# A change to a kernel

A Trainium2 kernel in raw Bass. Each change is traced through the code before it is run; then its result is given, and at the end why.

## The inputs

From the reference program:

~~~python
D_MODEL = 1024
BATCH = 1
SEQ = 512
DEPTH = 2
HEAD_DIM = 64
N_TOK_HEADS = 12
N_KV_HEADS = 3
GQA_GROUP = N_TOK_HEADS // N_KV_HEADS
N_MEM_HEADS = 4
N_MEM = 256
Q_W = N_TOK_HEADS * HEAD_DIM
KV_W = N_KV_HEADS * HEAD_DIM
QM_W = N_MEM_HEADS * HEAD_DIM
IN_W = Q_W + 2 * KV_W + QM_W
MIX_WIDTH = Q_W + QM_W
D_FF = -(-8 * D_MODEL // (3 * 256)) * 256
N_MIXERS = 3
BLOCK = 128
A_RADIUS = 128
C_GROUPS = ((128, 1), (512, 4), (2048, 16))
ROPE_THETA = 500000.0
ROPE_DIMS = HEAD_DIM // 4
AXIAL_THETA = 10000.0
GRID_W = 64
EPS = 1e-6
N_A = (DEPTH + 2) // N_MIXERS
N_B = (DEPTH + 1) // N_MIXERS
ATTN_SCALE = HEAD_DIM ** -0.5
DEPTH_2 = 1
RW_HEADS = 8
RW_HEAD_DIM = 64
RW_DIM = RW_HEADS * RW_HEAD_DIM
W_LORA = 64
A_LORA = 64
G_LORA = 128
GN_EPS = 64e-5
MLA_HEADS = 8
QK_NOPE = 64
QK_ROPE = 32
V_HEAD = 64
Q_LORA = 384
KV_LORA = 256
ROPE_THETA_2 = 10000.0
Q_BLOCK = 128
N_GROUPS = 4
EXPERTS_PER_GROUP = 8
N_EXPERTS = N_GROUPS * EXPERTS_PER_GROUP
TOP_K = 2
D_EXPERT = 256
def setup_inputs(seed=0):
    out = dict(first_inputs(seed))
    for name, value in second_inputs(seed + 1).items():
        if name != "x":
            out[name + "_2"] = value
    return out
def setup_inputs(seed=0):
    import zlib
    import numpy as np
    out = dict(_drawn_inputs(seed))
    spreads = {}
    factors = {'mem_norm_g': 2.865,
     'attn_sink': 8.0,
     'qk_norm_g': 7.762,
     'g_ffn_post': 2.87,
     'mix_norm_g_2': 5.446,
     'rw_w_up_2': 27.824,
     'rw_a0_2': 5.454,
     'rw_k_k_2': 24.824,
     'rw_k_a_2': 3.383,
     'rw_gn_w_2': 46.59,
     'rw_gn_b_2': 55.077,
     'mla_g_qa_2': 8.0,
     'mla_g_kva_2': 7.623,
     'ffn_norm_g_2': 14.521,
     'moe_b_group_2': 38.606,
     'moe_b_router_2': 44.701,
     'final_norm_g_2': 7.788}
    for name, (base, spread) in spreads.items():
        noise = np.random.default_rng([zlib.crc32(name.encode()), seed]).standard_normal(out[name].shape)
        drawn = base * np.exp(spread * noise) if base else spread * noise
        out[name] = __import__('jax').numpy.asarray(drawn.astype(out[name].dtype))
    for name, factor in factors.items():
        out[name] = (out[name] * factor).astype(out[name].dtype)
    return out
~~~

## The kernel

This version passes the check below. Parts that the changes do not touch are left out, as marked.

~~~python
from contextlib import ExitStack, nullcontext
import numpy as np
import concourse.bass as bass
from concourse import mybir
F32 = mybir.dt.float32
I32 = mybir.dt.int32
F32R = mybir.dt.float32r
U32 = mybir.dt.uint32
ALU = mybir.AluOpType
ACT = mybir.ActivationFunctionType
AX = mybir.AxisListType.X
P = 128
NT = 4
# ... lines 14 to 49 left out
    up = lambda n: (sc // (2 * n) == tc // (2 * n)) & (sc % (2 * n) < n) & (tc % (2 * n) >= n)
# ... lines 51 to 85 left out
    last = None
# ... lines 87 to 90 left out
    def up(self, *name):
        self.n += self.step
        self.at[name] = self.n
        self.by.last = (self.sem, self.n)
        return self.sem, self.step
# ... lines 96 to 98 left out
def build(nc, I, out, hn_scr, y_scr, x_scr, consts):
    with ExitStack() as ctx:
# ... lines 101 to 104 left out
        pe, vec, act, pool, queue = [Order() for _ in range(5)]
# ... lines 106 to 154 left out
        GR = place("GR", U0 + 20480, P)[0:103, :]
# ... lines 156 to 169 left out
        def bank(e, key, by, step, of=allb):
            b = of.ids[of.n % len(of.ids)]
            of.n += 1
            if freed[b] is not None:
                e.wait_ge(*freed[b][0][freed[b][1]])
            freed[b] = (by, step)
            key = key if isinstance(key, tuple) else (key,)
            assert key not in seat or not Mark.counting, key
            seat[key] = b
            return ps[b]
# ... lines 180 to 186 left out
        def tr(e, o, i):
            n = i.shape[0]
            return e.transpose(o, i, ident[0:n, 0:n])
        def p_unread(e, n, of=allb):
            b = of.ids[of.n % len(of.ids)]
            if freed[b] is not None:
                e.wait_ge(*freed[b][0][freed[b][1]])
            for _ in range(n):
                mm(e, ps[b][:, 0:P], ident, ident, True, True)
# ... lines 196 to 231 left out
        MKV = lambda l: 23 * l
        QKVJ = lambda l, c: 23 * l + 1 + c
# ... lines 234 to 238 left out
        d_const, d_mem, d_gain, d_small, d_first = [mark(n, queue, 16) for n in (
# ... lines 240 to 244 left out
        slot_done = {}
        T16J = [QKVJ(l, 2) for l in range(2)]
        def slot(j):
            return T16f if j in T16J else SL[j % 3][0]
        def load(e, j):
            if j in T16J:
                if j == T16J[1]:
# ... lines 252 to 254 left out
            if j >= 3:
                m, step = slot_done.get(j - 3, (d_ring[0], j - 3))
# ... lines 257 to 259 left out
        def loaded(e, j):
            e.wait_ge(*(d_t16 if j in T16J else d_ring[j % 3])[j])
# ... lines 262 to 276 left out
        p_norm, v_norm = mark("norm_turned", pe), mark("norm_step", vec)
# ... lines 278 to 285 left out
        def v_norm_scaled(e, tag, i):
# ... lines 287 to 289 left out
            e.tensor_scalar(ms, ms, eps6, None, ALU.add).then_inc(*v_norm.up(tag, "ms", i))
            e.wait_ge(*g_pow[tag, i])
            e.tensor_scalar(scr(i), src(i), rs, None, ALU.mult).then_inc(*v_norm.up(tag, "h", i))
        def v_norm_turned(e, tag, i):
            src, nt, D_, scr, g, dst = NORMS[tag]
            for k0 in range(0, D_ // P, 4):
                n = min(4, D_ // P - k0)
                iv = k4(held(tag, i, k0)[:, 0:n * P])
                e.wait_ge(*p_norm[tag, i, k0])
                e.tensor_tensor(dst[:, k0:k0 + n, i * P:(i + 1) * P], iv, g[:, k0:k0 + n].unsqueeze(2).broadcast_to((P, n, P)),
                                ALU.mult).then_inc(*v_norm.up(tag, "out", i, k0))
# ... lines 301 to 309 left out
        def p_norm_tile(e, tag, i):
            src, nt, D_, scr, g, dst = NORMS[tag]
            e.wait_ge(*v_norm[tag, "h", i])
            for k0 in range(0, D_ // P, 4):
                n = min(4, D_ // P - k0)
                bk = bank(e, (tag, i, k0), v_norm, (tag, "out", i, k0))
                for k in range(n):
                    t = tr(e, bk[:, k * P:k * P + P], scr(i)[:, (k0 + k) * P:(k0 + k + 1) * P])
                t.then_inc(*p_norm.up(tag, i, k0))
# ... lines 319 to 334 left out
        def v_take(e, j, n, start=0):
            e.wait_ge(*d_ring[j % 3][j])
            if j in wh_before:
                m, step = slot_done.get(wh_before[j], (d_ring[0], 0))
# ... lines 339 to 347 left out
        def p_mkv_bank(e, l, i, between=lambda k: None):
            loaded(e, MKV(l))
            w = slot_w(512)(slot(MKV(l)))
            bk = bank(e, ("mkv", l, i), a_mkv, ("vm", l, i))
            for k in range(8):
                between(k)
                t = mm(e, bk, MEMT[:, k, i * P:(i + 1) * P], w[:, k, :], k == 0, k == 7)
            t.then_inc(*p_mkv.up("mkv", l, i))
            slot_done[MKV(l)] = (p_mkv, ("mkv", l, 1))
        def a_mkv_bank(e, l, i):
            e.wait_ge(*p_mkv["mkv", l, i])
            bk = held("mkv", l, i)
            e.activation(KM[:, i, :], bk[:, 0:256], ACT.Copy).then_inc(*a_mkv.up("km", l, i))
            e.activation(VM[:, i, :], bk[:, 256:512], ACT.Copy).then_inc(*a_mkv.up("vm", l, i))
        def v_mkv_split(e, l, i, hp):
            e.wait_ge(*a_mkv["km", l, i])
            if (i, hp) != (0, 0):
                e.wait_ge(*p_mkv["kms", l, i if hp else 0, 1 - hp])
            kk = KM[:, i, 128 * hp:128 * hp + 128].rearrange("p (h d) -> p h d", h=2)
            o4 = KMH.rearrange("p (v h r d) -> p v h r d", v=2, h=2, r=2)
            for r in range(2):
                e.tensor_scalar(o4[:, 0, :, r, :].bitcast(I32), kk.bitcast(I32), -4096, None,
                                ALU.bitwise_and).then_inc(*v_mkv.up("hi", l, i, hp, r))
            e.wait_ge(*vec.last)
            for r in range(2):
                e.tensor_tensor(o4[:, 1, :, r, :], kk, o4[:, 0, :, r, :], ALU.subtract).then_inc(
                    *(v_mkv.up("split", l, i, hp) if r else v_mkv.up("lo", l, i, hp)))
        def p_mkv_turn(e, l, i, hp):
            bk = bank(e, ("kms", l, i, hp), a_mkv, ("kms", l, i, hp))
            e.wait_ge(*v_mkv["split", l, i, hp])
            for x in range(4):
                t = tr(e, bk[:, x * P:(x + 1) * P], KMH[:, x * P:(x + 1) * P])
# ... lines 380 to 384 left out
        p_qkv, v_qkv, a_qkv = mark("qkv_bank", pe), mark("qkv_step", vec), mark("qkv_moved", act)
# ... lines 386 to 391 left out
        moved = lambda l, i, c: (a_qkv if on_act(l, i, c) else v_qkv)["out", l, i, c]
        WQ1 = [both(f"WQ1{a}", U0 + c, 1024) for a, c in enumerate((20608, 21632, 22656, 13824))]
        WQ2 = both("WQ2", U0 + 16384, 3072)
        turned_rows = lambda i: lambda ap: ap[:, :, i * P:(i + 1) * P]
        def qkv_halves(c, k):
            if c == 1:
                a = 512 * k
                return WQ1[k // 2][1][:, a % 1024:a % 1024 + 512], SL[QKVJ(0, 1) % 3][1][:, a:a + 512]
            return WQ2[1][:, 384 * k:384 * k + 384], T16r[:, 384 * k:384 * k + 384]
        def v_qkv_half(e, c, a):
            ws = slice(1024 * a, 1024 * a + 1024)
            if a == 0:
                loaded(e, QKVJ(0, c))
            if c == 1:
                v_split(e, WQ1[a], tuple(t[:, ws] for t in SL[QKVJ(0, 1) % 3]), lambda ap: ap, "q", c, a)
            else:
                v_split(e, tuple(t[:, ws] for t in WQ2), (T16f[:, ws], T16r[:, ws]), lambda ap: ap, "q", c, a)
        def a_qkv_half(e, c, a):
            a_split(e, tuple(t[:, 1024 * a:1024 * a + 1024] for t in WQ2) if c == 2 else WQ1[a], lambda ap: ap, "q", c, a)
        def v_x_half(e, i):
            hi, raw = k4(XSC[:, i]), turned_rows(i)(HT)
            e.wait_ge(*p_norm["x", i, 4])
            e.tensor_scalar(hi.bitcast(I32), raw.bitcast(I32), -4096, None, ALU.bitwise_and).then_inc(*v_half.up("x", i, "mask"))
            e.wait_ge(*vec.last)
            e.wait_ge(*p_qkv["qkv", 0, i, 0])
            e.tensor_tensor(turned_rows(i)(k3(HTr)), raw, hi, ALU.subtract).then_inc(*v_half.up("x", i))
        def a_x_half(e, i):
            a_split(e, (XSC[:, i], i4(XSCr)[:, i]), lambda ap: ap, "x", i)
        def p_qkv_bank(e, l, i, c):
            c0, n = CHUNKS[c]
            bk = bank(e, ("qkv", l, i, c), a_qkv if on_act(l, i, c) else v_qkv, ("out", l, i, c))
            if l == 0 and c:
                e.wait_ge(*a_half["x", i])
                for k in range(8):
                    if i == 0:
                        e.wait_ge(*a_half["q", c, k // 2 if c == 1 else (384 * k + 383) // 1024])
                    x = (k4(i4(XSCr)[:, i])[:, k, :], turned_rows(i)(k3(HTr))[:, k, :])
                    t = mm3(e, bk[:, 0:n], x, qkv_halves(c, k), k == 0, k == 7)
            else:
                w = slot_w(n)(slot(QKVJ(l, c)))
                for k in range(8):
                    t = mm(e, bk[:, 0:n], HT[:, k, i * P:(i + 1) * P], w[:, k, :], k == 0, k == 7)
            t.then_inc(*p_qkv.up("qkv", l, i, c))
        def p_qkv_first(e):
            p_norm_tile(e, "x", 0)
            p_norm_tile(e, "x", 1)
            loaded(e, QKVJ(0, 0))
            for i in range(NT):
                e.wait_ge(*v_norm["x", "out", i, 4])
                p_qkv_bank(e, 0, i, 0)
                if i < 2:
                    p_norm_tile(e, "x", i + 2)
            for i in range(2):
                p_norm_tile(e, "mem", i)
            for i in range(NT):
# ... lines 447 to 464 stand in the diff
                    a_qkv_half(e, 1, a)
                a_qkv_bank(e, 0, i, 0)
                if i == 0:
                    for x in range(2):
                        a_x_half(e, x)
            for i in range(2, NT):
                a_x_half(e, i)
            for a in range(3):
                a_qkv_half(e, 2, a)
            for i in range(0, NT, 2):
                a_qkv_bank(e, 0, i, 1)
            a_mkv_bank(e, 0, 0)
# ... lines 477 to 484 stand in the diff
                v_norm_scaled(e, "mem", i)
            for i in range(1, NT, 2):
                for a in range(i - 1, i + 1):
                    v_qkv_half(e, 1, a)
                v_qkv_bank(e, 0, i, 0)
                for x in range(i - 1, i + 1):
                    v_x_half(e, x)
            for i in range(2):
                v_norm_turned(e, "mem", i)
            e.wait_ge(*vec.last)
            for a in range(3):
# ... lines 496 to 504 stand in the diff
            e.tensor_scalar(nsink, sink, -1.0, None, ALU.mult).then_inc(*v_qkv.up("nsink"))
# ... lines 506 to 541 stand in the diff
            for i in range(NT):
                v_head_norm(e, i)
                if i == 0:
                    v_mkv_split(e, 1, 0, 1)
                e.wait_ge(*vec.last)
                v_prepare(e, 1, 0, i)
        def a_qkv_bank(e, l, i, c):
            c0, n = CHUNKS[c]
            e.wait_ge(*p_qkv["qkv", l, i, c])
            e.activation(QKV[:, i, c0:c0 + n], held("qkv", l, i, c)[:, 0:n], ACT.Copy).then_inc(*a_qkv.up("out", l, i, c))
        def v_qkv_bank(e, l, i, c):
            c0, n = CHUNKS[c]
            e.wait_ge(*p_qkv["qkv", l, i, c])
            e.tensor_copy(QKV[:, i, c0:c0 + n], held("qkv", l, i, c)[:, 0:n]).then_inc(*v_qkv.up("out", l, i, c))
        def v_rotate(e, m, dst1, dst2, x1, x2, c, s, t1, t2, *name):
            e.wait_ge(*vec.last)
            e.tensor_tensor(t1, x1, s, ALU.mult).then_inc(*m.up(*name, 1))
            e.tensor_tensor(t2, x2, s, ALU.mult).then_inc(*m.up(*name, 2))
            e.wait_ge(*vec.last)
            e.tensor_tensor(dst1, x1, c, ALU.mult).then_inc(*m.up(*name, 3))
            e.tensor_tensor(dst2, x2, c, ALU.mult).then_inc(*m.up(*name, 4))
            e.wait_ge(*vec.last)
            e.tensor_tensor(dst1, dst1, t2, ALU.subtract).then_inc(*m.up(*name, 5))
# ... lines 565 to 571 stand in the diff
            x1, x2 = H15[:, :, :, 0:8], H15[:, :, :, 8:16]
            cb = k_("cosp").rearrange("p (i c) -> p i c", i=NT).unsqueeze(2).broadcast_to((P, NT, 15, 8))
            sb_ = k_("sinp").rearrange("p (i c) -> p i c", i=NT).unsqueeze(2).broadcast_to((P, NT, 15, 8))
            v_rotate(e, v_qkv, x1, x2, x1, x2, cb, sb_, TM[:, 0:480].rearrange("p (i h c) -> p i h c", i=NT, c=8),
                     TM[:, 480:960].rearrange("p (i h c) -> p i h c", i=NT, c=8), "ready", 0)
        def v_head_norm(e, i):
# ... lines 578 to 584 stand in the diff
            e.tensor_reduce(ms, sq, AX, ALU.add).then_inc(*v_qkv.up("sum", i))
            e.wait_ge(*vec.last)
            e.tensor_scalar(ms, ms, 1 / 64.0, eps6, ALU.mult, ALU.add).then_inc(*v_qkv.up("mean", i))
            e.wait_ge(*a_qkv["root", i])
            e.reciprocal(rs, ms).then_inc(*v_qkv.up("rs", i))
            e.wait_ge(*vec.last)
            e.tensor_tensor(H, H, rs.unsqueeze(2).broadcast_to((P, 15, 64)), ALU.mult).then_inc(*v_qkv.up("h", i))
            e.wait_ge(*vec.last)
            e.tensor_tensor(H[:, 0:12, :], H[:, 0:12, :], qkg[:, 0:64].unsqueeze(1).broadcast_to((P, 12, 64)),
                            ALU.mult).then_inc(*v_qkv.up("hq", i))
            e.tensor_tensor(H[:, 12:15, :], H[:, 12:15, :], qkg[:, 64:128].unsqueeze(1).broadcast_to((P, 3, 64)),
                            ALU.mult).then_inc(*v_qkv.up("hk", i))
            G5 = QKV[:, i, 0:960].rearrange("p (h a b c) -> p h a b c", a=2, b=2, c=16)
            cx = k_("cosx").rearrange("p (i a c) -> p i a c", i=NT, a=2)[:, i]
            sx = k_("sinx").rearrange("p (i a c) -> p i a c", i=NT, a=2)[:, i]
            v_rotate(e, v_qkv, G5[:, :, :, 0, :], G5[:, :, :, 1, :], G5[:, :, :, 0, :], G5[:, :, :, 1, :],
                     cx.unsqueeze(1).broadcast_to((P, 15, 2, 16)), sx.unsqueeze(1).broadcast_to((P, 15, 2, 16)),
                     TM[:, 32:512].rearrange("p (h a c) -> p h a c", a=2, c=16),
                     TM[:, 512:992].rearrange("p (h a c) -> p h a c", a=2, c=16), "ready", 1, i)
        def a_head_root(e, i):
            ms = TM[:, 0:15]
            e.wait_ge(*v_qkv["mean", i])
            e.activation(ms, ms, ACT.Sqrt).then_inc(*a_qkv.up("root", i))
        p_att, v_att, a_att = mark("att_bank", pe), mark("att_step", vec), mark("att_moved", act)
        AST = [[small(4) for _ in range(5)] for _ in range(2)]
        PTB = T16f.rearrange("p (b k n) -> p b k n", b=2, k=4)
        PTC = at("PTC", 24064, 2048).rearrange("p (k n) -> p k n", k=4)
        def unit(l, g, i):
            u = dict(name=(l, g, i), b=i % 2, scale=SCALE, mask=None, sink=None)
            qs, gb = slice(i * P, (i + 1) * P), g % 2
            if l == 2:
                n = (i + 1) * P
                u.update(n=n, scale=float(MSCALE), mask=k_("causal")[:, 512 - n:512], pt=PTC, o=YMT[:, 2 * g:2 * g + 2, qs],
                         qk=lambda h: [(QTh[0:96, h, qs], KTh[0:96, h, 0:n])],
                         pv=lambda h, k: VV[:, k, 4 * g + h, :], own=True)
                return u
            u.update(pt=PTB[:, u["b"]], o=HT[:, 2 * g:2 * g + 2, qs])
            if g == 3:
                u.update(n=256, qk=lambda h: [(QST[:, gb, h, qs], KMS[:, v, h, :]) for v in range(2)],
                         pv=lambda h, k: VM[:, k, 64 * h:64 * h + 64], own=True)
                return u
            k0, k1 = (max(0, i - 1), min(4, i + 2)) if l == 0 else (0, 4)
            ks = slice(k0 * P, k1 * P)
            u.update(n=(k1 - k0) * P, qk=lambda h: [(QST[:, gb, h, qs], KST[:, gb, v, ks]) for v in range(2)],
                     pv=lambda h, k: QKV[:, k0 + k, 960 + 64 * g:1024 + 64 * g], own=False)
            if l == 0:
                off = 128 if k0 == i else 0
                u.update(sink=slice(4 * g, 4 * g + 4), mask=k_("band")[:, off:off + u["n"]])
            return u
        def order_of(l, g=None):
            return [(l, g_, i) for g_ in (range(4) if g is None else (g,)) for i in range(4)]
        def before(units, n, gap):
            return units[n - gap] if n >= gap else None
        def p_scores(e, u):
# ... lines 639 to 686 left out
        def p_turns(e, u):
            e.wait_ge(*a_att["exp", u["name"], 3])
            for k in range(u["n"] // P):
                bk = bank(e, ("t", u["name"], k), v_att if on_vec(k) else a_att, ("pt", u["name"], k))
                for x, h in enumerate((0, 2, 1, 3)):
                    t = tr(e, bk[:, x * P:(x + 1) * P], PB[:, u["b"], h, k * P:(k + 1) * P])
# ... lines 693 to 710 left out
                e.wait_ge(*p_att["pv", old])
            for k in range(u["n"] // P):
                if not on_vec(k):
                    e.wait_ge(*turned(u, k))
                    e.activation(u["pt"][:, k, :], held("t", u["name"], k), ACT.Copy).then_inc(*a_att.up("pt", u["name"], k))
        def v_turns(e, u, old):
            if old and u["n"] > P:
                e.wait_ge(*p_att["pv", old])
            for k in range(u["n"] // P):
                if on_vec(k):
                    e.wait_ge(*turned(u, k))
                    e.tensor_copy(u["pt"][:, k, :], held("t", u["name"], k)).then_inc(*v_att.up("pt", u["name"], k))
        def p_values(e, u):
            bk = bank(e, ("o", u["name"]), v_att, ("o", u["name"]))
            nk = u["n"] // P
            for k in range(nk):
                if not u["own"]:
                    e.wait_ge(*(v_att if on_vec(k) else a_att)["pt", u["name"], k])
                    for r in range(2):
                        t = mm(e, bk[64 * r:64 * r + 64, 0:256], u["pv"](0, k), u["pt"][:, k, 256 * r:256 * r + 256],
                               k == 0, k == nk - 1)
            if u["own"]:
                for h in range(4):
                    r, m = h % 2, h // 2
                    for k in range(nk):
                        if h == 0:
                            e.wait_ge(*(v_att if on_vec(k) else a_att)["pt", u["name"], k])
                        t = mm(e, bk[64 * r:64 * r + 64, m * P:(m + 1) * P], u["pv"](h, k),
                               u["pt"][:, k, (2 * r + m) * P:(2 * r + m + 1) * P], k == 0, k == nk - 1)
            t.then_inc(*p_att.up("pv", u["name"]))
        def v_out(e, u):
            e.wait_ge(*p_att["pv", u["name"]])
            e.wait_ge(*a_att["r", u["name"]])
            two = lambda ap: ap[:, 0:256].rearrange("p (m q) -> p m q", m=2)
            e.tensor_tensor(u["o"], two(held("o", u["name"])), two(RDEN), ALU.mult).then_inc(*v_att.up("o", u["name"]))
        evac_q = lambda l, g, i: ("q", l, g, i)
        def p_prepare(e, l, g, i):
            hl = HL[i % 2]
            bk = bank(e, ("q", l, g, i), a_att, ("q", l, g, i))
            e.wait_ge(*v_att["ql", l, g, i])
            for h in range(4):
                t = tr(e, bk[:, h * P:(h + 1) * P], hl[:, h * P:(h + 1) * P])
            t.then_inc(*p_att.up("q", l, g, i))
            if g < 3:
                bk = bank(e, ("k", l, g, i), a_att, ("k", l, g, i))
                e.wait_ge(*v_att["kl", l, g, i])
                for v in range(2):
                    t = tr(e, bk[:, v * P:(v + 1) * P], hl[:, 512 + v * P:640 + v * P])
                t.then_inc(*p_att.up("k", l, g, i))
        def hl_before(l, g, i):
            if i >= 2:
                return p_att[("k" if g < 3 else "q"), l, g, i - 2]
            return p_att["k", l, g - 1, i + 2] if g else None
# ... lines 764 to 769 stand in the diff
                e.wait_ge(*hl_before(l, g, i))
            e.tensor_scalar(o4[:, :, 0, :].bitcast(I32), q4.bitcast(I32), -4096, None, ALU.bitwise_and).then_inc(
                *v_att.up("qh", l, g, i))
            e.wait_ge(*vec.last)
            e.tensor_tensor(o4[:, :, 1, :], q4, o4[:, :, 0, :], ALU.subtract).then_inc(*v_att.up("ql", l, g, i))
            if g < 3:
                k2 = QKV[:, i, 768 + 64 * g:832 + 64 * g].unsqueeze(1).broadcast_to((P, 2, 64))
                kv = hl[:, 512:768].rearrange("p (v r d) -> p v r d", v=2, r=2)
                e.tensor_scalar(kv[:, 0].bitcast(I32), k2.bitcast(I32), -4096, None, ALU.bitwise_and).then_inc(
                    *v_att.up("kh", l, g, i))
                e.wait_ge(*vec.last)
                e.tensor_tensor(kv[:, 1], k2, kv[:, 0], ALU.subtract).then_inc(*v_att.up("kl", l, g, i))
        def a_prepare(e, l, g, i):
            gb = g % 2
            if g >= 2:
                e.wait_ge(*p_att["s", (l, g - 2, 3), 3])
            e.wait_ge(*p_att["q", l, g, i])
            e.activation(QST[:, gb, :, i * P:(i + 1) * P], held("q", l, g, i).rearrange("p (h q) -> p h q", h=4),
                         ACT.Copy).then_inc(*a_att.up("q", l, g, i))
            if g < 3:
                e.wait_ge(*p_att["k", l, g, i])
                e.activation(KST[:, gb, :, i * P:(i + 1) * P], held("k", l, g, i)[:, 0:256].rearrange(
                    "p (v q) -> p v q", v=2), ACT.Copy).then_inc(*a_att.up("k", l, g, i))
        def prepared_before(n):
            g = n // 4
            return [(g + 1, i) for i in ((0,), (1,) if g else (0, 1), (2, 3), ())[n % 4]] if g < 3 else []
        MEM_AT = {3: (1, 0), 6: (1, 1)}
        def made_ready(e, l, n, prepare, memory):
            for g, i in prepared_before(n):
                prepare(e, l, g, i)
            if n in MEM_AT:
                memory(e, l, *MEM_AT[n])
        def p_attention(e, l, names):
# ... lines 803 to 811 stand in the diff
                if n + 2 < len(us):
                    if l < 2:
                        made_ready(e, l, n + 2, p_prepare, p_mkv_turn)
                        if (n + 2) % 4 == 0:
                            g = (n + 2) // 4
                            e.wait_ge(*a_att["k" if g < 3 else "q", l, g, 3])
                            if g == 3:
                                e.wait_ge(*a_mkv["kms", l, 1, 1])
                    p_scores(e, us[n + 2])
                p_values(e, u)
        def v_attention(e, l, names, beside=lambda n: None):
            us = [unit(*n) for n in names]
            ahead = 1 if l == 2 else 2
            for n in range(ahead):
                v_maxima(e, us[n], None)
                if l < 2:
                    made_ready(e, l, n + 1, v_prepare, v_mkv_split)
            for n, u in enumerate(us):
                v_divide(e, u)
                if ahead == 1 and n + 1 < len(us):
                    v_maxima(e, us[n + 1], before(names, n + 1, 2))
                if n:
                    v_out(e, us[n - 1])
                v_turns(e, u, before(names, n, 1 if l == 2 else 2))
                if ahead == 2 and n + 2 < len(us):
                    v_maxima(e, us[n + 2], before(names, n + 2, 2))
                if n + 3 < len(us) and l < 2:
                    made_ready(e, l, n + 3, v_prepare, v_mkv_split)
                beside(n)
            v_out(e, us[-1])
        def a_attention(e, l, names, beside=lambda n: None):
# ... lines 843 to 848 stand in the diff
                    a_exps(e, us[n + 1], before(names, n + 1, 2))
                a_turns(e, u, before(names, n, 1 if l == 2 else 2))
                a_divisors(e, u, before(names, n, 1))
                if n + 2 < len(us) and l < 2:
                    made_ready(e, l, n + 2, a_prepare, a_mkv_turn)
                beside(n)
        p_post, v_post, a_post = mark("post_bank", pe), mark("post_step", vec), mark("post_squared", act)
        MS_H, MS, RS, MS2, RS2 = small(8), small(4), small(4), small(4), small(4)
        OB = [place(f"OB{i}", U0 + 8192 + i * D, D) for i in range(NT)]
        XS = [place(f"XS{i}", U0 + 4096 + i * D, D) for i in range(NT)]
        JB, WT = place("JB", U0 + 12288, D), place("WT", U0 + 18432, D)
        ZH, ZL = both("ZH", U0 + 7168, 4096), both("ZL", U0 + 11264, 4096)
        POST = {}
        for l in range(2):
            POST["wo", l] = dict(o=lambda i: OB[i], junk=lambda i: JB, scr=lambda i: XS[i], g=gcol("g_ffn_pre", l),
                                 split=((T16f, T16r), (HTf, HTr)))
            POST["dn", l] = dict(o=lambda i: T16[:, i], junk=lambda i: T16[:, i], scr=lambda i: PB2 if i % 2 else WT,
                                 g=gcol("g_mix_pre", 1) if l == 0 else gcol("mix_norm_g_2"),
                                 split=(ZH, ZL) if l else None)
        def p_post_turn(e, tag, i, of=allb):
            scr = POST[tag]["scr"](i)
            for q in range(2):
                bk = bank(e, (tag, "T", i, q), v_post, (*tag, "out", i, q), of)
                e.wait_ge(*v_post[(*tag, "normed", i)])
                for k in range(4):
                    t = tr(e, bk[:, k * P:k * P + P], scr[:, (4 * q + k) * P:(4 * q + k + 1) * P])
                t.then_inc(*p_post.up(*tag, "T", i, q))
        def a_post_half(e, tag, h, i):
            junk = POST[tag]["junk"](i)
            e.wait_ge(*p_post[(*tag, "bank", h, i)])
            e.wait_ge(*act.last)
            e.activation(junk[:, 512 * h:512 * h + 512], held(*tag, h, i), ACT.Square, scale=1 / 32.0,
                         accum_out=MS_H[:, 4 * h + i:4 * h + i + 1]).then_inc(*a_post.up(*tag, "half", h, i))
        def v_post_half(e, tag, h, i):
            c = slice(512 * h, 512 * h + 512)
            e.wait_ge(*a_post[(*tag, "half", h, i)])
            e.tensor_tensor(POST[tag]["o"](i)[:, c], held(*tag, h, i), ROW[:, c], ALU.mult).then_inc(
                *v_post.up(*tag, "half", h, i))
        def v_post_out(e, tag, i, q):
            g = POST[tag]["g"]
            e.wait_ge(*p_post[(*tag, "T", i, q)])
            e.tensor_tensor(HT[:, 4 * q:4 * q + 4, i * P:(i + 1) * P], k4(held(tag, "T", i, q)),
                            g[:, 4 * q:4 * q + 4].unsqueeze(2).broadcast_to((P, 4, P)), ALU.mult).then_inc(
                *v_post.up(*tag, "out", i, q))
        tile_of = lambda i: lambda ap: k3(ap)[:, :, i * P:(i + 1) * P]
        def v_post_high(e, tag, i):
            hi, lo = POST[tag]["split"]
            e.tensor_scalar(tile_of(i)(hi[0]).bitcast(I32), tile_of(i)(HTf).bitcast(I32), -4096, None,
                            ALU.bitwise_and).then_inc(*v_half.up(*tag, i, "mask"))
        def v_post_low(e, tag, i):
            hi, lo = POST[tag]["split"]
            e.tensor_tensor(tile_of(i)(lo[1]), tile_of(i)(HTf), tile_of(i)(hi[0]), ALU.subtract).then_inc(
                *v_half.up(*tag, i))
        def v_post_step(e, tag, i, mean_beside=lambda: None, square_beside=lambda: None):
# ... lines 903 to 960 left out
        def p_wo(e, l):
# ... lines 962 to 983 left out
            for h in range(2):
                slot_done[WOJ(l, h)] = (p_post, (*tag, "bank", h, 3))
# ... lines 986 to 1060 left out
        def p_gate_up(e, l):
# ... lines 1062 to 1072 left out
            slot_done[GUJ(l, 0)] = (p_gu, (l, 0, 1, 1))
            for c in range(1, 11):
# ... lines 1075 to 1077 left out
                slot_done[GUJ(l, c)] = (p_gu, (l, c, 1, 1))
# ... lines 1079 to 1106 left out
        def p_down(e, l):
# ... lines 1108 to 1117 left out
            for n in range(4):
# ... lines 1119 to 1134 left out
                slot_done[DNJ(l, n)] = (p_post, (*tag, "part", n, 3))
            for n in (4, 5):
                slot_done[DNJ(l, n)] = (p_post, (*tag, "bank", n - 4, 3))
# ... lines 1138 to 1148 left out
            if l == 0:
                p_mkv_bank(e, 1, 0, lambda k: p_post_turn(e, tag, 2) if k == 2 else None)
# ... lines 1151 to 1218 left out
        def p_columns(e):
# ... lines 1220 to 1223 left out
            slot_done[ZJ[0]] = (p_z, ("z", 13))
            halved(e, ("dn", 1), 3)
            for s4, (c0, nc_) in enumerate(ZC):
                if s4 == 0:
                    continue
                if s4 == 1:
# ... lines 1230 to 1233 left out
                    slot_done[ZJ[1]] = (p_z, ("z", c0 + nc_ - 1))
# ... lines 1235 to 1241 left out
                slot_done[ZJ[s4]] = (p_z, ("z", c0 + nc_ - 1))
# ... lines 1243 to 1344 left out
        def p_rows(e, j):
# ... lines 1346 to 1357 left out
            if j == 0:
                p_unread(e, 10, sideb)
# ... lines 1360 to 1489 left out
        def p_front(e, j):
# ... lines 1491 to 1493 left out
            if j == 0:
                p_unread(e, 6, mainb)
# ... lines 1496 to 1514 left out
            for x, src in enumerate((lambda m: v_[:, m * P:(m + 1) * P], lambda m: KH[:, m * P:(m + 1) * P],
                                     lambda m: BH[:, m * P:(m + 1) * P], lambda m: ARt[:, m, 0:128])):
                bk = bank(e, ("T", j, x), a_rw, ("T", j, x), mainb)
                for m in range(4):
                    t = tr(e, bk[:, m * P:(m + 1) * P], src(m))
# ... lines 1520 to 1575 left out
        def p_middle(e, j):
            GM, Vt = GMS[j % 2], VT[j % 2]
            if j == 0:
                p_unread(e, 8, mainb)
# ... lines 1580 to 1799 left out
        def v_angles(e):
# ... lines 1801 to 1804 left out
            e.wait_ge(*d_small["all"])
# ... lines 1806 to 1842 left out
        def p_latent(e, other):
            for name, j_, n, x in (("cq", CQJ, 384, 0), ("ck", CKJ, 288, 0)):
# ... lines 1845 to 1856 left out
                slot_done[j_] = (p_la, (name, 3))
# ... lines 1858 to 1860 left out
            for i in range(NT):
                e.wait_ge(*v_norm["qd", "out", i, 0])
# ... lines 1863 to 1868 left out
            slot_done[QUJ] = (p_la, ("qu", 3, 1))
            loaded(e, KVJ)
            w = slot_w(1024, 0, 2)(slot(KVJ))
            for i in range(NT):
                e.wait_ge(*v_norm["kd", "out", i, 0])
# ... lines 1874 to 1878 left out
            slot_done[KVJ] = (p_la, ("kv", 3, 1))
            for g in range(2):
                for s, src in ((0, QS), (1, KF)):
                    for h in range(4):
# ... lines 1883 to 1886 left out
                        for i in range(4):
                            t = tr(e, bk[0:96, i * P:(i + 1) * P], src[:, i, 4 * g + h, :])
                        t.then_inc(*p_la.up("hT", g, s, h))
                if g == 0:
                    p_unread(e, 12)
# ... lines 1892 to 2010 left out
        def p_branches(e):
            hh = (k3(GX[1]), k3(HTr))
            for q in range(4):
# ... lines 2014 to 2024 left out
                slot_done[BRJ(q)] = (p_ga, ("br", q, 1, 1))
# ... lines 2026 to 2036 left out
                slot_done[GTJ(q)] = (p_ga, ("ga", q, 1, 1))
# ... lines 2038 to 2080 left out
        def p_hn_turn(e, i):
            for q in range(2):
                bk = bank(e, ("hn", i, q), v_ou, ("h", i, q))
                e.wait_ge(*v_ou["hn", i])
                for k in range(4):
                    t = tr(e, bk[:, k * P:k * P + P], HN[i][:, (4 * q + k) * P:(4 * q + k + 1) * P])
# ... lines 2087 to 2094 left out
        def p_out(e):
            for h in range(2):
# ... lines 2097 to 2111 left out
                slot_done[OUTJ(h)] = (p_ou, ("ou", h, 3))
            p_logits(e, 2)
            p_hn_turn(e, 3)
            p_unread(e, 10)
            p_logits(e, 3)
        def v_out_stage(e):
            e.wait_ge(*d_small["all"])
# ... lines 2119 to 2222 left out
        def p_router(e):
            p_unread(e, 13)
# ... lines 2225 to 2231 left out
            p_unread(e, 8)
            p_places(e, "idx", 0, 16, "unused")
            p_unread(e, 20)
# ... lines 2235 to 2434 left out
        def s_first_experts(e):
            m, step = slot_done.get(GTJ(3), (d_ring[0], 0))
# ... lines 2437 to 2478 left out
        def p_expert_x(e, n):
            xg = XG[par(n)]
            for hf in range(2):
                bk = bank(e, ("xT", n, hf), v_mo, ("xT", n, hf), of_block(n))
                e.wait_ge(*d_gat[par(n)][n])
                for k in range(4):
                    t = tr(e, bk[:, k * P:(k + 1) * P], xg.rearrange("p (q k) -> p k q", k=8)[:, 4 * hf + k, :])
# ... lines 2486 to 2559 left out
        def p_expert_down(e, n):
            a, aT = ACTB[n % 2], AT_[n % 2]
            if n == LAST - 1:
                p_unread(e, 8)
# ... lines 2564 to 2568 left out
            for k in range(2):
                t = tr(e, bk[:, k * P:(k + 1) * P], a.rearrange("p (q k) -> p k q", k=2)[:, k, :])
# ... lines 2571 to 2632 left out
        def experts(e, final, ends=(), **parts):
            blocks(e, 0, 16, **parts)
            e.wait_ge(*v_ro["eb"])
            e.wait_ge(*d_fill["all"])
# ... lines 2637 to 2711 left out
        def s_final(e):
            for i in range(NT):
                e.wait_ge(*v_fin["out", i])
                e.dma_start(out_v[:, i, :], X[:, i, :]).then_inc(*d_out[i].up("all"))
            for i in range(NT):
                e.wait_ge(*d_out[i]["all"])
# ... lines 2718 to 2721 left out
        def sync(e):
            for i in range(NT):
                e.dma_start(X[:, i], I["x"][0, i * P:(i + 1) * P, :]).then_inc(*d_x[i].up("all"))
            e.dma_start(C[:, 0:P], consts[:, 0:P]).then_inc(*d_first.up("ident"))
            rows, r0 = [], 0
            for name, l, n in GROWS:
# ... lines 2728 to 2731 left out
                rows.append((GR[r0:r0 + n, :], v))
                r0 += n
            for dst, v in rows[:2]:
                e.dma_start(dst, v).then_inc(*d_first.up("gains"))
            load(e, QKVJ(0, 0))
            e.dma_start(MEMI[:, 0:2, :], I["mem"][0].rearrange("(i p) d -> p i d", p=P)).then_inc(*d_mem.up("all"))
            load(e, MKV(0))
            load(e, QKVJ(0, 1))
            load(e, QKVJ(0, 2))
            e.dma_start(C[:, P:], consts[:, P:]).then_inc(*d_const.up("all"))
            for dst, v in rows[2:]:
                e.dma_start(dst, v).then_inc(*d_gain.up("all"))
            e.dma_start(sink, I["attn_sink"][0].partition_broadcast(P)).then_inc(*d_small.up("all"))
            e.dma_start(qkg, I["qk_norm_g"][0].rearrange("a d -> (a d)").partition_broadcast(P)).then_inc(*d_small.up("all"))
            e.dma_start(rb[:, 0:4], I["moe_b_group_2"][0].partition_broadcast(P)).then_inc(*d_small.up("all"))
            e.dma_start(rb[:, 4:36], I["moe_b_router_2"][0].partition_broadcast(P)).then_inc(*d_small.up("all"))
            e.dma_start(rw[:, :, 0:4], w3(I["moe_w_group_2"][0], 0, 8, 0, 4), allow_slow_non_contiguous=True).then_inc(
                *d_small.up("all"))
            e.dma_start(rw[:, :, 4:36], w3(I["moe_w_router_2"][0], 0, 8, 0, 32)).then_inc(*d_small.up("all"))
            e.dma_start(fg, I["ffn_norm_g_2"][0].rearrange("(p k) -> p k", k=8)).then_inc(*d_small.up("all"))
            e.dma_start(posi.bitcast(I32), I["positions_2"][0].rearrange("(i p) -> p i", p=P),
                        allow_slow_non_contiguous=True).then_inc(*d_small.up("all"))
# ... lines 2754 to 2756 left out
            for j in range(WOJ(0, 0), len(jobs)):
                load(e, j)
                if j in range(GUJ(0, 3), GUJ(0, 9)):
                    b = 4 * (j - GUJ(0, 3))
                    e.dma_start(y_scr[b * P:(b + 4) * P, :], I["x"][0]).then_inc(*d_fill.up("all"))
# ... lines 2762 to 2777 left out
        def tensor(e):
            e.wait_ge(*d_first["gains"])
            tr(e, bank(e, "gc", v_norm, ("gc",))[:, 0:16], GR[0:16]).then_inc(*p_norm.up("gc"))
# ... lines 2781 to 2789 left out
            slot_done[MISCJ] = (p_rw, ("gate", 3))
# ... lines 2791 to 2796 left out
        def vector(e):
            e.wait_ge(*p_norm["gc"])
            e.tensor_copy(GC[:, 0:16], held("gc")[:, 0:16]).then_inc(*v_norm.up("gc"))
# ... lines 2800 to 2816 left out
        def scalar(e):
            for i in range(NT):
                e.wait_ge(*d_x[i]["all"])
                a_norm_tile(e, "x", i)
            e.wait_ge(*d_mem["all"])
# ... lines 2822 to 2839 left out
        def gpsimd(e):
            e.memset(nhalf, -0.5).then_inc(*g_pow.up("half"))
            e.wait_ge(*g_pow["half"])
            def norm(tag):
                for i in range(NORMS[tag][1]):
                    g_root(e, NS[tag][0][:, i:i + 1], NS[tag][1][:, i:i + 1], v_norm[tag, "ms", i], tag, i)
# ... lines 2846 to 2858 left out
            e.wait_ge(*d_fill["all"])
# ... lines 2860 to 2906 left out
~~~

## The check

Each version is built for the chip and then run in the instruction-level simulator with its race detector on. The run must end, and the outputs must be finite and agree with the reference within bounds. A version can fail by a data race, a semaphore race, a deadlock, NaN or inf, wrong values, a read of memory that it has not written, or a refusal by the build. The simulator fills memory that was never written with NaN and refuses most reads of bytes that still belong to an earlier tile.

## Change 1, to the kernel above

~~~diff
--- before.py
+++ after.py
@@ -447,18 +447,17 @@
                 p_qkv_bank(e, 0, i, 1)
             e.wait_ge(*v_norm["mem", "out", 1, 4])
             p_mkv_bank(e, 0, 0)
+            e.wait_ge(*d_gain["all"])
+            tr(e, bank(e, "gains", v_norm, ("gains",))[:, 0:103], GR).then_inc(*p_norm.up("gains"))
             for i in range(NT):
                 p_qkv_bank(e, 0, i, 2)
                 if i % 2 == 0:
                     p_mkv_turn(e, 0, 0, i // 2)
+                if i:
+                    p_prepare(e, 0, 0, i - 1)
             for c in range(2):
                 slot_done[QKVJ(0, c)] = (p_qkv, ("qkv", 0, 3, c))
-            p_mkv_bank(e, 0, 1)
-            slot_done[T16J[0]] = slot_done[MKV(0)]
-            e.wait_ge(*d_gain["all"])
-            tr(e, bank(e, "gains", v_norm, ("gains",))[:, 0:103], GR).then_inc(*p_norm.up("gains"))
-            for i in range(NT):
-                p_prepare(e, 0, 0, i)
+            p_prepare(e, 0, 0, 3)
         def a_qkv_first(e):
             for i in range(0, NT, 2):
                 for a in range(i, i + 2):
@@ -477,8 +476,9 @@
             for i in (0, 2):
                 a_qkv_bank(e, 0, i, 2)
                 a_mkv_turn(e, 0, 0, i // 2)
-            a_mkv_bank(e, 0, 1)
-            for i in range(NT):
+                if i == 0:
+                    a_prepare(e, 0, 0, 0)
+            for i in range(1, NT):
                 a_prepare(e, 0, 0, i)
         def v_qkv_first(e):
             for i in range(2):
@@ -496,9 +496,6 @@
                 v_qkv_half(e, 2, a)
             for i in range(1, NT, 2):
                 v_qkv_bank(e, 0, i, 1)
-            for i in (1, 3):
-                v_mkv_split(e, 0, 0, i // 2)
-                v_qkv_bank(e, 0, i, 2)
             e.wait_ge(*d_const["all"])
             v_rope_first(e)
             e.wait_ge(*d_small["all"])
@@ -506,36 +503,45 @@
             e.wait_ge(*p_norm["gains"])
             e.tensor_copy(GC[:, 16:103], held("gains")[:, 16:103]).then_inc(*v_norm.up("gains"))
             e.wait_ge(*vec.last)
-            for i in range(NT):
+            for i in range(2):
                 v_prepare(e, 0, 0, i)
+            for i in (1, 3):
+                v_mkv_split(e, 0, 0, i // 2)
+                v_qkv_bank(e, 0, i, 2)
+                v_prepare(e, 0, 0, 2 + i // 2)
         def p_qkv_second(e):
             for i in range(NT):
                 e.wait_ge(*v_post["dn", 0, "out", i, 1])
-                for c in range(3):
+                for c in range(3 if i < 2 else 2):
                     if i == 0:
                         loaded(e, QKVJ(1, c))
                     p_qkv_bank(e, 1, i, c)
                 if i < 2:
                     p_mkv_turn(e, 1, 0, i)
-                if i:
-                    p_prepare(e, 1, 0, i - 1)
+                if i % 2:
+                    p_prepare(e, 1, 0, i // 2)
             for c in range(2):
                 slot_done[QKVJ(1, c)] = (p_qkv, ("qkv", 1, 3, c))
-            p_mkv_bank(e, 1, 1)
-            slot_done[T16J[1]] = slot_done[MKV(1)]
-            p_unread(e, 12)
-            p_prepare(e, 1, 0, 3)
+            for i in (2, 3):
+                p_qkv_bank(e, 1, i, 2)
+                p_prepare(e, 1, 0, i)
         def a_qkv_second(e):
             a_mkv_bank(e, 1, 0)
             for i in range(NT):
-                for c in range(3):
+                for c in range(2):
                     a_qkv_bank(e, 1, i, c)
                 if i < 2:
+                    a_head_root(e, i)
+                    a_qkv_bank(e, 1, i, 2)
                     a_mkv_turn(e, 1, 0, i)
-                if i:
-                    a_prepare(e, 1, 0, i - 1)
-                a_head_root(e, i)
-            a_mkv_bank(e, 1, 1)
+                if i == 2:
+                    a_head_root(e, 2)
+                if i % 2:
+                    a_prepare(e, 1, 0, i // 2)
+            a_qkv_bank(e, 1, 2, 2)
+            a_head_root(e, 3)
+            a_prepare(e, 1, 0, 2)
+            a_qkv_bank(e, 1, 3, 2)
             a_prepare(e, 1, 0, 3)
         def v_qkv_second(e):
             v_mkv_split(e, 1, 0, 0)
@@ -565,7 +571,7 @@
             e.tensor_tensor(dst2, dst2, t1, ALU.add).then_inc(*m.up(*name))
         def v_rope_first(e):
             for i in range(NT):
-                for c in range(3):
+                for c in range(2):
                     if on_act(0, i, c):
                         e.wait_ge(*a_qkv["out", 0, i, c])
             H15 = QKV[:, :, 0:960].rearrange("p i (h d) -> p i h d", d=64)
@@ -578,7 +584,7 @@
             H = QKV[:, i, 0:960].rearrange("p (h d) -> p h d", d=64)
             sq = PBf[:, 0:960].rearrange("p (h d) -> p h d", d=64)
             ms, rs = TM[:, 0:15], TM[:, 16:31]
-            e.wait_ge(*a_qkv["out", 1, i, 2])
+            e.wait_ge(*a_qkv["out", 1, i, 1])
             e.wait_ge(*vec.last)
             e.tensor_tensor(sq, H, H, ALU.mult).then_inc(*v_qkv.up("sq", i))
             e.wait_ge(*vec.last)
@@ -764,6 +770,8 @@
         def v_prepare(e, l, g, i):
             hl = HL[i % 2]
             c0 = 256 * g if g < 3 else 1152
+            if g == 3:
+                e.wait_ge(*moved(l, i, 2))
             q4 = QKV[:, i, c0:c0 + 256].rearrange("p (h d) -> p h d", h=4)
             o4 = hl[:, 0:512].rearrange("p (h v d) -> p h v d", h=4, v=2)
             if hl_before(l, g, i):
@@ -803,9 +811,13 @@
             us = [unit(*n) for n in names]
             for n in range(2):
                 if n and l < 2:
-                    p_unread(e, 8 - l)
+                    p_mkv_bank(e, l, 1)
+                    slot_done[T16J[l]] = slot_done[MKV(l)]
                     made_ready(e, l, n, p_prepare, p_mkv_turn)
                 p_scores(e, us[n])
+            if l < 2:
+                for i in range(NT):
+                    e.wait_ge(*moved(l, i, 2))
             for n, u in enumerate(us):
                 p_turns(e, u)
                 p_divisors(e, u)
@@ -843,6 +855,7 @@
             us = [unit(*n) for n in names]
             a_exps(e, us[0], None)
             if l < 2:
+                a_mkv_bank(e, l, 1)
                 made_ready(e, l, 1, a_prepare, a_mkv_turn)
             for n, u in enumerate(us):
                 if n + 1 < len(us):
~~~

### Trace

1. Hunks in order.
- `p_qkv_first`: the `gains` turn moves ahead of the chunk-2 matmuls; `p_prepare(0,0,i-1)` moves inside that loop; `p_mkv_bank(0,1)` and `slot_done[T16J[0]]` leave.
- `a_qkv_first`: `a_prepare(0,0,0)` moves between the chunk-2 copies; `a_mkv_bank(0,1)` leaves.
- `v_qkv_first`: `v_mkv_split` and the chunk-2 copies move after rope and are interleaved with `v_prepare`.
- `p/a_qkv_second`: chunk 2 of tiles 2 and 3 comes last, prepares are reordered, `p_unread` goes, mkv bank 1 leaves.
- `v_rope_first` waits on chunks 0 and 1 only; `v_head_norm` waits on chunk 1.
- `v_prepare` for g=3 gains `moved(l,i,2)`.
- `p_attention`: mkv bank 1 replaces `p_unread`, and four `moved` waits are added.
- `a_attention`: `a_mkv_bank(l,1)` follows the first exps.

2. Do rope and head norm still wait for all they read? `qkv_halves` gives chunk 1 512 columns and chunk 2 384; `IN_W` is 768+384+256 = 1408, so chunk 2 is columns 1024 to 1407. Rope and head norm touch `QKV[:, i, 0:960]`, which ends inside chunk 1. Odd-tile chunks in layer 0 are Vector's own copies, and `v_rotate` opens with `e.wait_ge(*vec.last)`. Chunk-2 copies running beside them write disjoint bytes.

3. Who orders the chunk-2 readers? They are `q4` at g=3 (`c0` = 1152) and the values `960+64*g`: g=0 ends at 1024, g=1 and g=2 lie in chunk 2. `q4` has the new `moved(l,i,2)`. The values are read by `p_values`, after the four waits on `moved(l, i, 2)` for i=0..3. For g=0, chunk 1 reaches PE through Vector's rope or norm wait and then `v_att["ql"...]`. Both kinds of reader are covered.

4. Layer-0 startup, run as a ring of eight banks (`bank` takes `of.ids[of.n % len]`; the length of `allb` is not printed). The allocations are:
- 0–3 qkv(0..3,c1), 4 mkv00, 5 gains, 6 qkv0c2, 7 kms00
- 8 qkv1c2, 9–10 q0/k0, 11 qkv2c2, 12 kms01
- 13–14 q1/k1, 15 qkv3c2, 16–19 q2,k2,q3,k3

Each waits for the allocation eight earlier. 8–11 need the chunk-1 copies, early on both engines. 12 needs mkv00 `vm`, emitted before Act's chunk-2 loop. 13 needs the gains copy, which Vector emits before `v_prepare(0)`. 14 and 15 need Act's qkv0c2 and kms00 copies, ahead of `a_prepare(0)`. 16 needs Vector's qkv1c2 copy, emitted before `v_prepare(2)`. 17–19 need Act's q0, k0 and qkv2c2.

5. Could Vector close a cycle there? Its order is prepare 0, prepare 1, split(0,0), copy 1, prepare 2, split(0,1), copy 3, prepare 3. PE's kms00 needs only split(0,0). Split(0,1) waits for `p_mkv["kms",0,0,0]`, already passed. Prepare 2 waits for `p_att["k",0,0,0]`, which PE issues after qkv1c2 and kms00. Prepare 3 waits for k1, which PE reaches after kms01, so after split(0,1). Copy 3 needs qkv3c2, right behind k1. Act's prepare 0 needs only PE q0/k0. There is no cycle.

6. Does the gains move lose anything? `d_gain` still precedes the turn. `GR` starts at U0+20480 and is 128 words; `WQ1` parts begin at 20608, 21632, 22656 and 13824, and `WQ2` is 16384–19456. No listed split buffer overlaps `GR`. Sync issues those DMAs after `load(QKVJ(0,2))`, before anything that waits for attention.

7. Layer 1: is there a cycle through the roots? Act has root 0 after c0/c1 of tile 0; Vector's mean 0 needs only chunk 1. Root 1 follows c0/c1 of tile 1; Vector first runs split(1,0,1), which waits for PE kms(1,0,0), already issued after qkv0c2. Act's a_prepare 0 needs `v_prepare(0)`, before norm 1. Root 2 needs norm 2, behind prepare 1, whose `hl_before` is None. Root 3 needs norm 3, behind prepare 2, which waits for k0; it also needs chunk 1 of tile 3, copied before a_prepare 1.

PE's qkv(2,c2) is the 17th allocation and waits for q0's copy, in Act before tile 2. The next, q2, waits for k0's copy; k2 waits for qkv(2,c0); qkv(3,c2) for qkv(2,c1). Act has passed these before it needs the new results.

8. mkv bank 1 inside attention, taking four score banks per unit (the body of `p_scores` is left out). Continuing layer 0: 20–23 s0, 24 mkv01, 25–28 q/k of (1,0),(1,1), 29–32 s1. 24 needs q2's copy; 28–31 need Vector's maxima of unit 0; 32 needs `vm` of mkv01. Act's order is exps(0), `a_mkv_bank(l,1)`, prepares, exps(1), which meets 24 and 32; Vector takes the maxima of unit 0 first in `v_attention`. Turns start at 33, needing Act's copy of 25, emitted before exps(1).

9. Are mkv operands still alive, and is the result in time? The weights are released by `slot_done[T16J[l]] = slot_done[MKV(l)]`, still assigned, so job 6 (slot 0) and job 29 (slot 2) wait for the moved matmul. `MEMT` had to outlive layer-0 attention for layer 1 anyway. `KM[:,1]` is read by `v_mkv_split` after `a_mkv["km"]`; `VM[:,1]` at g=3 after `a_mkv["kms",l,1,1]`, later on Act.

10. PTB is `T16f`, which also holds the chunk-2 weights. Its first write waits for a turn PE issues after qkv(3,c2) in both layers. TensorE matmuls complete in program order, as the Trainium skill's TensorE page states, so that write follows those reads. `HT` is overwritten only by `v_out`, after `pv`.

11. Do `HL`, `QST` and `KST`, written earlier than before, lie over `XSC` or `WQ2`, still being read by layer-0 chunk 2? Their placements are left out. PE q0 comes after chunk 2 of tiles 0 and 1, so an `XSC` tile 0 or 1 would already be finished; nothing printed shows an overlap. The removed `p_unread` calls write unread banks and carry no needed wait in the lines printed.

12. Forecast: no printed line yields a cycle, a lost wait or a stale read. The riskiest new access is PE's read of chunk-2 values, closed by `e.wait_ge(*moved(l, i, 2))`. The remaining doubt is a data race by unseen aliasing of the attention buffers during layer-0 chunk 2. The version is expected to pass.

Verdict before the run: it passes the check (chance of passing: 73 in 100).

### Result

The version passed the check. It also gave the right result on a Trainium2 chip.

## Why change 1 passed

A near version deadlocked:

~~~text
DeadlockException: Deadlock detected!
simulate(): machine quiescent with 41 timeline(s) still parked — deadlock:
  core 0 I-1276: parked on SemWait { wait: SyncWait { sync_type: semaphore, id: 124, ant_name: Some("mkv_split"), wait_mode: sem_ge_imm, wait_value: Some(8), wait_reg: None }, receive_overhead_ns: 29 }
  core 0 I-12947: parked on SemWait { wait: SyncWait { sync_type: semaphore, id: 129, ant_name: Some("att_bank"), wait_mode: sem_ge_imm, wait_value: Some(4), wait_reg: None }, receive_overhead_ns: 7 }
[cut]
~~~

From that version to this one:

~~~diff
--- before.py
+++ after.py
@@ -448,4 +448,6 @@
             e.wait_ge(*v_norm["mem", "out", 1, 4])
             p_mkv_bank(e, 0, 0)
+            e.wait_ge(*d_gain["all"])
+            tr(e, bank(e, "gains", v_norm, ("gains",))[:, 0:103], GR).then_inc(*p_norm.up("gains"))
             for i in range(NT):
                 p_qkv_bank(e, 0, i, 2)
@@ -457,6 +459,4 @@
                 slot_done[QKVJ(0, c)] = (p_qkv, ("qkv", 0, 3, c))
             p_prepare(e, 0, 0, 3)
-            e.wait_ge(*d_gain["all"])
-            tr(e, bank(e, "gains", v_norm, ("gains",))[:, 0:103], GR).then_inc(*p_norm.up("gains"))
         def a_qkv_first(e):
             for i in range(0, NT, 2):
@@ -501,4 +501,6 @@
             e.wait_ge(*d_small["all"])
             e.tensor_scalar(nsink, sink, -1.0, None, ALU.mult).then_inc(*v_qkv.up("nsink"))
+            e.wait_ge(*p_norm["gains"])
+            e.tensor_copy(GC[:, 16:103], held("gains")[:, 16:103]).then_inc(*v_norm.up("gains"))
             e.wait_ge(*vec.last)
             for i in range(2):
@@ -507,10 +509,5 @@
                 v_mkv_split(e, 0, 0, i // 2)
                 v_qkv_bank(e, 0, i, 2)
-                if i == 1:
-                    for x in (2, 3):
-                        v_prepare(e, 0, 0, x)
-            e.wait_ge(*p_norm["gains"])
-            e.tensor_copy(GC[:, 16:103], held("gains")[:, 16:103]).then_inc(*v_norm.up("gains"))
-            e.wait_ge(*vec.last)
+                v_prepare(e, 0, 0, 2 + i // 2)
         def p_qkv_second(e):
             for i in range(NT):
~~~

The easiest place to break is the reuse of `HL` in layer 0. `hl = HL[i % 2]` gives tiles 1 and 3 one buffer, so `v_prepare(e, 0, 0, 3)` waits through `hl_before` for `p_att["k", 0, 0, 1]`. PE turns tile 1 only in trip i=2, after `p_mkv_turn(e, 0, 0, 1)`, and that turn waits for `v_mkv["split", 0, 0, 1]` from Vector. So split(0,1) must precede prepare 3 on Vector. The line `v_prepare(e, 0, 0, 2 + i // 2)` keeps this: prepare 2 in trip 1, then split(0,1), the copy and prepare 3 in trip 3.

The near version ran `for x in (2, 3)` inside `if i == 1`, so prepare 3 stood before split(0,1). The message fits by count. Tile 1's k turn is the fourth `att_bank` increment (q0, k0, q1, k1), which is the wait for 4. Each split gives four increments (two `hi`, `lo`, `split`), so the wait for 8 is the second split. PE and Vector waited for each other. That I-1276 is PE's and I-12947 Vector's is likely, since the message names no engine. The deciding rule comes from the code: each engine's program is issued in order, and the waits closed a ring.

The gains move is not needed for this explanation; moving it alone was not run.

The trace in hindsight. The forecast was right. Step 5 decided it: prepare 3 waits for k1, which PE reaches only after kms01 and so after split(0,1), and Vector issues that split first. This is the very order the near version reversed. Step 8 counts four score banks per unit while the body of `p_scores` is left out, and step 4 assumes eight banks in `allb`. Step 11 left open whether `HL`, `QST` and `KST` alias `XSC` or `WQ2`; the clean run with the race detector does not settle that, but shows no race between them in the simulator, and the right result on the chip agrees.

To carry over. When buffer-filling steps are interleaved with other steps on one engine, follow each fill's wait for the buffer's former reader to the other engine, and check that nothing queued before that reader waits for a step placed after the fill.
